# A change to a kernel

A Trainium2 kernel in raw Bass. Each change is traced through the code before it is run; then its result is given, and at the end why.

## The inputs

From the reference program:

~~~python
D_MODEL = 1024
BATCH = 1
SEQ = 512
DEPTH = 1
CHUNK = 64
N_META = 16
D_MIX = D_MODEL
HEAD_DIM = 64
LRU_WIDTH = D_MIX // 4
LRU_HEADS = LRU_WIDTH // HEAD_DIM
CONV_A = 4
LRU_C = 8.0
FOX_WIDTH = D_MIX // 2
FOX_HEADS = FOX_WIDTH // HEAD_DIM
Q_BLOCK = 128
RWKV_WIDTH = D_MIX - LRU_WIDTH - FOX_WIDTH
RWKV_HEADS = RWKV_WIDTH // HEAD_DIM
W_RANK = 64
A_RANK = 64
G_RANK = 128
V_RANK = 32
GN_EPS = 64e-5
A_COLS = 2 * LRU_WIDTH
B_COLS = 3 * FOX_WIDTH + FOX_HEADS
C_COLS = 3 * RWKV_WIDTH + W_RANK + A_RANK + G_RANK
D_IN = A_COLS + B_COLS + C_COLS
C_SPLITS = (RWKV_WIDTH, 2 * RWKV_WIDTH, 3 * RWKV_WIDTH, 3 * RWKV_WIDTH + W_RANK, 3 * RWKV_WIDTH + W_RANK + A_RANK)
D_FF = 2816
CONV_F = 3
EPS = 1e-6
DEPTH_2 = 2
GRID_W = 64
CTX_LEN = 256
A_Q_HEADS = 8
A_KV_HEADS = 2
A_GROUP = A_Q_HEADS // A_KV_HEADS
A_WINDOW = 128
A_BLOCK = 128
B_HEADS = 4
NA_ROWS = 8
NA_COLS = 16
C_CHANNELS = 256
C_CONV_WIDTH = 31
A_Q_W = A_Q_HEADS * HEAD_DIM
A_KV_W = A_KV_HEADS * HEAD_DIM
def setup_inputs(seed=0):
    out = dict(first_inputs(seed))
    for name, value in second_inputs(seed + 1).items():
        if name != "x":
            out[name + "_2"] = value
    return out
def setup_inputs(seed=0):
    import zlib
    import numpy as np
    out = dict(_drawn_inputs(seed))
    spreads = {}
    factors = {'lru_gate_a_b': 29.652,
     'lru_gate_x_b': 8.0,
     'rwkv_w_up': 8.0,
     'rwkv_ln_b': 5.088,
     'ctx_2': 7.267,
     'c_ctx_2': 2.995,
     'b_mod_2': 8.0,
     'a_sink_2': 42.024,
     'nat_bias_2': 64.0,
     'conv_b_2': 8.0,
     'conv_ln_g_2': 22.104,
     'conv_ln_b_2': 53.144}
    for name, (base, spread) in spreads.items():
        noise = np.random.default_rng([zlib.crc32(name.encode()), seed]).standard_normal(out[name].shape)
        drawn = base * np.exp(spread * noise) if base else spread * noise
        out[name] = jnp.asarray(drawn.astype(out[name].dtype))
    for name, factor in factors.items():
        out[name] = (out[name] * factor).astype(out[name].dtype)
    return out
~~~

## The kernel

This version passes the check below. Parts that the changes do not touch are left out, as marked.

~~~python
import collections
from contextlib import ExitStack
import numpy as np
import concourse.bass as bass
from concourse import mybir
F32 = mybir.dt.float32
ALU = mybir.AluOpType
ACT = mybir.ActivationFunctionType
AX = mybir.AxisListType
P = 128
D = 1024
KD = D // P
SEQ = 512
N_META = 16
T1 = SEQ + N_META
HALF1 = T1 // 2
HD = 64
BANK = 512
NEG = -1e30
LRU_W = 256
FOX_W = 512
FOX_HEADS = FOX_W // HD
# ... lines 23 to 25 left out
FT = D_FF // P
CH = 16
# ... lines 28 to 31 left out
RMS_EPS = 1e-6
CTX = 256
T2 = SEQ + CTX
NT2 = T2 // P
NTL = SEQ // P
LAYERS = 2
# ... lines 38 to 40 left out
N_EXP = 16
CAP_L = 2 * SEQ // N_EXP
CAP_C = 2 * CTX // N_EXP
# ... lines 44 to 50 left out
BIAS_ROWS = 2 * GRID_H - 1
BIAS_PAD = 128
RING = 8
LENT = (3, 4)
CHUNK = 2048
def constants():
    p = np.arange(P)
    f = np.float32
    parts = {}
    parts["ident"] = np.eye(P)
    parts["ones"] = np.ones((P, P))
    parts["fold"] = p[:, None] % 32 == np.arange(2)[None, :]
    parts["head_ones"] = (p[:, None] // HD == p[None, :] // HD)
    parts["causal"] = np.where(p[None, :] <= p[:, None], 0, -NEG)
    same = p[:, None] // CH == p[None, :] // CH
    upper = same & (p[:, None] < p[None, :])
    upper_in = same & (p[:, None] <= p[None, :])
    lower = same & (p[:, None] > p[None, :])
    parts["mask_u"] = np.concatenate([-1.0 * upper, 1.0 * upper], 1)
    parts["mask_o"] = np.concatenate([-1.0 * upper_in, 1.0 * upper_in], 1)
# ... lines 71 to 76 stand in the diff
    parts["token"] = p[:, None] + P * np.arange(NT2)[None, :]
    parts["band"] = np.concatenate([np.where(p[None, :] >= p[:, None], 0, -NEG), np.zeros((P, P + CTX)),
                                    np.where(p[None, :] <= p[:, None], 0, -NEG)], 1)
    rot = np.zeros((P, P))
    for m in range(P):
        first = (m % 32) < 16
        rot[m + 16 if first else m - 16, m] = -1.0 if first else 1.0
    parts["rot"] = rot
    n_freq = HD // 4
    inv = (f(10000.0) ** (-np.arange(n_freq, dtype=f) / f(n_freq))).astype(f)
    t = np.arange(SEQ)
    ang = np.zeros((P, SEQ), f)
    for m in range(P):
# ... lines 90 to 104 left out
        at, n = {}, 0
# ... lines 106 to 108 left out
        packed.append((np.ascontiguousarray(np.concatenate([np.asarray(parts[x], f) for x in names], 1)), at))
# ... lines 110 to 121 left out
    at, n = {}, 0
    for name in names:
        at[name] = n
# ... lines 125 to 128 left out
N_IN, N_OUT, N_UP, N_DOWN = 12, 4, FT, FT // 2
N_MOD, N_IN2, N_OUT2 = 24, 8, 4
N_DELTA = 4
N_FIRST = N_DELTA + 8
# ... lines 133 to 136 left out
        self.sem, self.base = sem, 0
    def of(self, n):
        return self.base + n
    def close(self, n):
        self.base += n
class Steps:
    def __init__(self, eng, sem):
        self.eng, self.sem, self.n = eng, sem, 0
# ... lines 145 to 147 left out
    def free(self, ins):
        ins.then_inc(self.sem, 1)
        self.n += 1
    def join(self):
        self.eng.wait_ge(self.sem, self.n)
    def tell(self, sem):
        self.join()
        self.eng.sem_inc(sem, 1)
class Stream:
    def __init__(self, ring, loaded, chunks, slots):
        self.loaded, self.chunks, self.slots = loaded, chunks, slots
# ... lines 159 to 162 left out
        self.limit = len(chunks)
        self.ahead, self.loads = [], None
        self.freed_by = {}
        self.before, self.turn = [], []
        last = {}
# ... lines 168 to 171 left out
    def take(self):
        self.taken += 1
        return self.taken - 1
    def lend(self, slot, ap, clear=None):
# ... lines 176 to 178 left out
    def slot(self, n):
        return self.home[self.slots[n]]
    def landed(self, n):
        return self.loaded[self.slots[n]], 16 * self.turn[n]
    def wait(self, eng, n):
        eng.wait_ge(*self.landed(n))
    def freed(self, n, sem, value):
        self.freed_by[n] = (sem, value)
    def issue(self, sp):
        for dst, src in self.ahead:
            sp.dma_start(dst, src).then_inc(self.loads, 16)
        self.ahead = []
# ... lines 191 to 205 left out
    out, at = [], 0
# ... lines 207 to 211 left out
def products(k, groups, evacuate, beside=None):
    nc = k.nc
    ready, free_v, free_s = k.sig["product"], k.sig["taken_v"], k.sig["taken_s"]
    places = groups[0]["places"]
    def turn(i):
        return i // 2 + 1
# ... lines 218 to 237 left out
        def _(dve):
            steps = k.steps(dve, "v")
            if beside:
                beside[0](dve, steps)
            for i in range(0, len(groups), 2):
                dve.wait_ge(ready.sem, ready.of(i + 1))
                finish(steps, free_v.sem, evacuate(k, "v", i, steps))
            dve.wait_ge(free_v.sem, free_v.of((len(groups) + 1) // 2))
        @block.scalar
        def _(act):
            steps = k.steps(act, "s")
            if beside:
                beside[1](act, steps)
            for i in range(1, len(groups), 2):
                act.wait_ge(ready.sem, ready.of(i + 1))
                finish(steps, free_s.sem, evacuate(k, "s", i, steps))
            if len(groups) > 1:
                act.wait_ge(free_s.sem, free_s.of(len(groups) // 2))
        @block.sync
        def _(sp):
            k.stream.issue(sp)
# ... lines 259 to 268 left out
def copy_out(k, who, out, src, scale=None, bias=None):
# ... lines 270 to 285 left out
    loads = k.sig["load"]
    with k.nc.Block() as block:
        @block.sync
        def _(sp):
            for dst, src in pairs:
                sp.dma_start(dst, src).then_inc(loads.sem, 16)
            k.stream.issue(sp)
            sp.wait_ge(loads.sem, loads.of(16 * len(pairs)))
    loads.close(16 * len(pairs))
def arrive(k, n):
    loads = k.sig["load"]
    with k.nc.Block() as block:
        @block.sync
        def _(sp):
            sp.wait_ge(loads.sem, loads.of(16 * n))
    loads.close(16 * n)
def to_channels(k, tiles, dst, scale, bias=None):
    groups, todo = [], []
    for src, n, at, which in tiles:
        for c in range(0, KD, 4):
            bank = len(groups) % 8
            groups.append(dict(places=8, tr=[(k.ps[0:P, bank, j * P:j * P + n], src[:, (c + j) * P:(c + j + 1) * P], n)
                                             for j in range(4)]))
            todo.append((bank, c, n, at, which))
    def take(k, who, i, steps):
        bank, c, n, at, which = todo[i]
        return [copy_out(k, who, dst[:, c + j, at:at + n], k.ps[:, bank, j * P:j * P + n],
                         scale(which, c + j), bias(which, c + j) if bias else None) for j in range(4)]
    products(k, groups, take)
# ... lines 315 to 319 left out
        self.chunks = [k.stream.take() for _ in range(N_MOD)]
    def multiply(self, pe, j, bank):
        k = self.k
        mm = None
# ... lines 324 to 335 left out
    def freed(self, j, sem, value):
        if j < N_MOD:
            self.k.stream.freed(self.chunks[j], sem, value)
# ... lines 339 to 352 left out
def attention(k, pairs, prob, modulation=None, before=None):
# ... lines 354 to 356 left out
    turned, pt_ready, out_ready, out_taken = sg["turned"], sg["pt"], sg["out"], sg["out_taken"]
    N = len(pairs)
    NB = len(prob)
    n_mod = Modulation.STEPS if modulation else 0
    assert n_mod <= N
    with ExitStack() as ctx:
        sb = k.alloc(ctx)
# ... lines 364 to 367 left out
        S = [k.psf[:, 2 * BANK * h:2 * BANK * (h + 1)] for h in range(2)]
# ... lines 369 to 373 left out
        with nc.Block() as block:
# ... lines 375 to 388 left out
                def turn(i):
                    u = pairs[i]
                    n, nt = u["n"], len(u["tiles"])
                    if i >= 1:
                        pe.wait_ge(pt_ready.sem, pt_ready.of(i))
                    for h in range(2):
                        pe.wait_ge(probs.sem, probs.of(2 * i + h + 1))
                        for t, (col, _) in enumerate(u["tiles"]):
                            mm = pe.transpose(T[0:u["turn"], h * nt + t, 0:n], prob[i % NB][0:n, h, col:col + u["turn"]],
                                              k.c("ident")[0:n, 0:n])
                    mm.then_inc(turned.sem, 1)
# ... lines 400 to 407 left out
                    for t, (_, kn) in enumerate(u["tiles"]):
# ... lines 409 to 424 left out
            def _(dve):
# ... lines 426 to 459 left out
                def take(i):
                    u = pairs[i]
                    dve.wait_ge(out_ready.sem, out_ready.of(i + 1))
                    steps.free(dve.tensor_copy(u["out"], O[:, 0:u["n"]]))
                    if i < n_mod:
                        modulation.collect(dve, steps, i, O)
                    steps.tell(out_taken.sem)
# ... lines 467 to 480 left out
            def _(act):
                def exps(i):
                    u = pairs[i]
                    n = u["n"]
                    for h in range(2):
                        act.wait_ge(maxed.sem, maxed.of(2 * i + h + 1))
                        pr = prob[i % NB][0:n, h, 0:full(u)]
                        act.activation(pr, pr, ACT.Exp, bias=nmin[0:n, i % 4, h:h + 1], scale=-1.0,
                                       accum_out=rsum[0:n, i % 4, h:h + 1]).then_inc(exped.sem, 1)
                def copies(i):
                    u = pairs[i]
                    nt = len(u["tiles"])
                    act.wait_ge(turned.sem, turned.of(i + 1))
                    if i >= 2:
                        act.wait_ge(out_ready.sem, out_ready.of(i - 1))
                    act.copy(probT[0:u["turn"], i % 2, 0:2 * nt, 0:u["n"]],
                             T[0:u["turn"], 0:2 * nt, 0:u["n"]]).then_inc(pt_ready.sem, 1)
# ... lines 498 to 505 left out
            def _(sp):
                k.stream.issue(sp)
# ... lines 508 to 511 left out
def token_tiles(src_x, src_meta):
    return [(src_meta, N_META, 0, 0)] + [(src_x[:, j, :], P, N_META + P * j, 0) for j in range(NTL)]
def rms_scale(k, jobs):
    nc = k.nc
    squared, rooted, meant = k.sig["squared"], k.sig["rooted"], k.sig["meant"]
    with ExitStack() as ctx:
        sb = k.alloc(ctx)
        junk = sb("junk", [P, 2, D])
        ssq = sb("ssq", [P, 8])
        root = sb("root", [P, 8])
        with nc.Block() as block:
            @block.scalar
            def _(act):
                def root_of(i):
                    n = jobs[i][2]
                    act.wait_ge(meant.sem, meant.of(i + 1))
                    act.activation(root[0:n, i:i + 1], ssq[0:n, i:i + 1], ACT.Sqrt).then_inc(rooted.sem, 1)
                for i, (x, out, n, gain, res) in enumerate(jobs):
                    if i >= 2:
                        act.wait_ge(squared.sem, squared.of(i - 1))
                    act.activation(junk[0:n, i % 2, :], x, ACT.Square,
                                   accum_out=ssq[0:n, i:i + 1]).then_inc(squared.sem, 1)
# ... lines 534 to 537 left out
            def _(dve):
                steps = k.steps(dve, "v")
                def scale(i):
                    x, out, n, gain, res = jobs[i]
                    dve.wait_ge(rooted.sem, rooted.of(i + 1))
# ... lines 543 to 548 left out
                for i, (x, out, n, gain, res) in enumerate(jobs):
                    dve.wait_ge(squared.sem, squared.of(i + 1))
                    dve.tensor_scalar(ssq[0:n, i:i + 1], ssq[0:n, i:i + 1], 1.0 / D, RMS_EPS, ALU.mult,
                                      ALU.add).then_inc(meant.sem, 1)
                    if i >= 1:
                        scale(i - 1)
                scale(len(jobs) - 1)
                steps.join()
            @block.sync
            def _(sp):
                k.stream.issue(sp)
    for s in (squared, rooted, meant):
        s.close(len(jobs))
def halves(ap):
    return ap.rearrange("p (h t) -> p h t", h=2)
# ... lines 564 to 596 stand in the diff
def delta_rule(k, hT, OT, mixed, forget):
    nc = k.nc
    GT = [(0, 1), (2, 3), (4,)]
    kap, bet, kti, rho, bend, kend, vv, G, bonusT = (mixed[:, i] for i in range(9))
    with ExitStack() as ctx:
        sb = k.alloc(ctx)
        Wend = sb("Wend", [P, 2, NCH])
        with ExitStack() as inner:
            mixer_inputs(k, k.alloc(inner), hT, OT, G, bonusT, kap, bet, kti, rho, bend, kend, vv, Wend, forget)
        k.stream.ahead = [(hT[:, 0:KD - 1, :].rearrange("p k t -> p (k t)"), k.spill[:, SPILL_Q:SPILL_K + 3 * T1])]
        X = sb("X", [P, 2, HD])
        modulation = Modulation(k, hT[:, KD - 1, 0:BANK].rearrange("p (a c) -> p a c", a=2), 0)
        with nc.Block() as block:
            @block.vector
            def _(dve):
                steps = k.steps(dve, "v")
                steps(dve.memset(X[:, :, :], 0.0))
            @block.scalar
            def _(act):
                steps = k.steps(act, "s")
                steps(act.activation(k.cond[:, :, :], k.cond[:, :, :], ACT.Silu))
        for tiles in GT:
            with ExitStack() as scope:
                chunk_group(k, k.alloc(scope), tiles, X, OT, kap, bet, kti, rho, bend, kend, vv, Wend, modulation)
SPILL_Q, SPILL_K, SPILL_V = 2 * T1, 6 * T1, 10 * T1
N_SPILL = SPILL_V + 5 * FOX_W
# ... lines 623 to 625 left out
def mixer_inputs(k, sb, hT, OT, G, bonusT, kap, bet, kti, rho, bend, kend, vv, Wend, forget):
    nc, c1, c, stream = k.nc, k.c1, k.c, k.stream
    ps = k.ps
    sg_ = k.sig
    ready, taken = sg_["product"], sg_["taken_s"]
    shifted, activated, summed, read_s, read_v = (sg_[n] for n in ("tokens_shifted", "low", "made", "moved", "taken_v"))
    decays, exps, squares, crossed = (sg_[n] for n in ("fine", "fin2", "meant", "meant2"))
    conved, forgot, logged, scaled, tanhed, doubled, rooted, mixed = (sg_[n] for n in (
# ... lines 634 to 641 left out
    a, sg, kk, tmp, norm = t1[:, 0:2, :], t1[:, 2:4, :], t1[:, 4:6, :], bonusT, cum
    r, kr, v = pc[:, 0:2, 1:], pc[:, 2:4, 1:], pc[:, 4:6, 1:]
    wt, at_, gt = pc[0:HD, 6, 1:], pc[HD:P, 6, 1:], pc[:, 7, 1:]
    flat = k.h1[:, :, :].rearrange("p t d -> p (t d)")
    PAD = 3
    ya, u, rg, ig = (flat[:, 2 * T1 * i:2 * T1 * (i + 1)].rearrange("p (g t) -> p g t", g=2) for i in range(4))
    at = 8 * T1
# ... lines 649 to 667 left out
    with nc.Block() as block:
        @block.tensor
        def _(pe):
            def project(i):
                n, j, kind, x = jobs[i]
                if n is not None and jobs[i - 1][0] != n:
                    stream.wait(pe, n)
                if i >= 2:
                    pe.wait_ge(taken.sem, taken.of(i - 1))
                bank = 2 * (i % 2)
                if kind == "v":
                    at, m = tokens[j]
                    s = stream.slot(n).rearrange("p (k c) -> p k c", k=KD)
                    for c_ in range(KD):
                        mm = pe.matmul(ps[0:m, bank, 0:256], hT[:, c_, at:at + m], s[:, c_, :], start=c_ == 0, stop=c_ == KD - 1,
                                       skip_group_check=True)
                else:
                    m = FOX_HEADS if kind == "forget" else P
                    lhs = (lambda c_: wf[:, c_, :]) if kind == "forget" else column_chunk(k, n, j)
# ... lines 687 to 691 left out
                if n is not None and (i + 1 == len(jobs) or jobs[i + 1][0] != n):
                    stream.freed(n, ready.sem, ready.of(i + 1))
# ... lines 694 to 936 left out
        def _(sp):
            stream.issue(sp)
# ... lines 939 to 951 left out
def chunk_group(k, sb, tiles, X, OT, kap, bet, kti, rho, bend, kend, vv, Wend, modulation):
    nc, c = k.nc, k.c
    ps = k.ps
# ... lines 955 to 970 left out
    made, moved, multiplied = k.sig["made"], k.sig["moved"], k.sig["multiplied"]
    def ts(t):
        return slice(P * t, P * t + (P if t < NTL else N_META))
    def steps_of(it):
# ... lines 975 to 1066 left out
        def dv9(dve):
            x = lambda bank: ps[:, b0 + bank, 0:2 * P].rearrange("p (g t) -> p g t", g=2)[:, :, 0:n]
            res = [dve.tensor_tensor(gT[:, it, :, 0:n], x(0), rho[:, :, ts(t)], ALU.add),
# ... lines 1070 to 1108 left out
    at = {x: i + 1 for i, x in enumerate(order)}
    with nc.Block() as block:
        @block.tensor
        def _(pe):
            for s, it in order:
                if s >= 1:
                    pe.wait_ge(moved.sem, moved.of(at[s - 1, it]))
                lists[it][s][0](pe).then_inc(made.sem, 1)
        @block.vector
        def _(dve):
            steps = k.steps(dve, "v")
            k.v_steps = steps
            for s, it in order:
                dve.wait_ge(made.sem, made.of(at[s, it]))
                for x in lists[it][s][1](dve):
                    steps.free(x)
                steps.tell(moved.sem)
    made.close(n_t * n_steps)
    moved.close(n_t * n_steps)
    chunks = [(it, ch) for it in range(n_t) for ch in range(ns[it] // CH)]
# ... lines 1129 to 1133 left out
        def _(pe):
            for i, (it, ch) in enumerate(chunks):
                pe.wait_ge(moved.sem, moved.of(i + 1))
                for p in range(2):
                    for g in range(2):
                        b = slice(HD * p, HD * p + HD)
                        mm = pe.matmul(ps[b, 2 * (i % 2) + p, g * HD:(g + 1) * HD], aT[b, it, g, ch, :], xs[b, g, i, :],
                                       start=True, stop=True, skip_group_check=True)
                mm.then_inc(made.sem, 1)
                if i < n_mod:
                    modulation.multiply(pe, first + i, ps[:, 4 + i % 2, :]).then_inc(multiplied.sem, 1)
                    modulation.freed(first + i, multiplied.sem, multiplied.of(i + 1))
        @block.sync
        def _(sp):
            k.stream.issue(sp)
# ... lines 1149 to 1169 left out
    with nc.Block() as block:
        @block.tensor
        def _(pe):
            for i, (it, ch) in enumerate(chunks):
                for p in range(2):
                    for g in range(2):
                        b = slice(HD * p, HD * p + HD)
                        mm = pe.matmul(ps[b, 2 * it + p, g * P + ch * CH:g * P + ch * CH + CH], xs[b, g, i, :],
                                       gT[b, it, g, ch * CH:ch * CH + CH], start=True, stop=True, skip_group_check=True)
            mm.then_inc(made.sem, 1)
        @block.vector
        def _(dve):
            steps = k.steps(dve, "v")
            dve.wait_ge(made.sem, made.of(1))
            for it in range(n_t):
                for p in range(2):
                    b = slice(HD * p, HD * p + HD)
                    n = ns[it]
                    x = ps[b, 2 * it + p, 0:2 * P].rearrange("p (g t) -> p g t", g=2)[:, :, 0:n]
                    steps.free(dve.tensor_tensor(OT[b, :, ts(tiles[it])], x, hT_[b, it, :, 0:n], ALU.add))
            steps.join()
    made.close(1)
def group_norm(k, sb, OT, bonusT, G, forget, decay):
    nc, c, c1, ps = k.nc, k.c, k.c1, k.ps
    sq = sb("sq", [P, 2, T1])
    eps = sb("eps", [P, 1])
    made, moved, spread, copied, rooted = (k.sig[n] for n in ("made", "moved", "product", "taken_s", "rooted"))
# ... lines 1197 to 1199 left out
    with nc.Block() as block:
        @block.tensor
        def _(pe):
            def head_sums(src, g):
# ... lines 1204 to 1206 left out
                mm.then_inc(made.sem, 1)
            def broadcast(i):
                h, half = i // 2, i % 2
                if i >= 4:
                    pe.wait_ge(copied.sem, copied.of(i - 3))
# ... lines 1212 to 1218 left out
            for g in range(2):
                pe.wait_ge(moved.sem, moved.of(g + 1))
# ... lines 1221 to 1224 left out
        def _(act):
            def copy(i):
                h, half = i // 2, i % 2
                act.wait_ge(spread.sem, spread.of(i + 1))
                act.copy(decay[:, h, half * HALF1:(half + 1) * HALF1], ps[:, 4 + i % 4, 0:HALF1]).then_inc(copied.sem, 1)
            for i in range(4):
                copy(i)
            act.wait_ge(moved.sem, moved.of(2))
            for g in range(2):
                act.wait_ge(made.sem, made.of(3 + g))
                act.activation(halves(sq[:, g, :]), sums(g), ACT.Sqrt, scale=1.0 / HD, bias=eps[:, :]).then_inc(rooted.sem, 1)
            for i in range(4, N):
                copy(i)
            act.wait_ge(copied.sem, copied.of(N))
        @block.vector
        def _(dve):
            steps = k.steps(dve, "v")
            steps.free(dve.memset(eps[:, :], GN_EPS))
            for g in range(2):
                x = OT[:, g, :]
                dve.wait_ge(made.sem, made.of(g + 1))
                steps(dve.scalar_tensor_tensor(halves(x), sums(g), -1.0 / HD, halves(x), ALU.mult, ALU.add))
                dve.tensor_tensor(sq[:, g, :], x, x, ALU.mult).then_inc(moved.sem, 1)
            for g in range(2):
                x, y = OT[:, g, :], sq[:, g, :]
                dve.wait_ge(rooted.sem, rooted.of(g + 1))
# ... lines 1251 to 1255 left out
        def _(sp):
            k.stream.issue(sp)
# ... lines 1258 to 1268 left out
def forgetting(k, qT, kT, v, decay, mixT):
# ... lines 1270 to 1272 left out
        at, n = place[t]
# ... lines 1274 to 1276 left out
        return work
    pairs = []
    for t in reversed(range(5)):
        at, n = place[t]
        width = at + n
        for hp in range(FOX_HEADS // 2):
            heads = [slice(HD * h, HD * h + HD) for h in range(2)]
            pairs.append(dict(n=n, width=width, sink=None, turn=P if t else N_META, before=None if hp else forbid(t),
                              scores=[[(0, qT[b, hp, at:at + n], kT[b, hp, 0:width])] for b in heads],
                              adds=[[(0, decay[0:n, 2 * hp + h, 0:width])] for h in range(2)],
                              tiles=[place[s] for s in range(t + 1)],
                              values=[[v[0:place[s][1], s, P * hp + HD * h:P * hp + HD * h + HD] for s in range(t + 1)]
                                      for h in range(2)],
                              out=mixT[:, 2 + hp, at:at + n]))
# ... lines 1291 to 1322 stand in the diff
        sb = k.alloc(ctx)
# ... lines 1324 to 1335 stand in the diff
        with nc.Block() as block:
            ready = k.sig["product"]
            @block.tensor
            def _(pe):
                for cc in range(N_DOWN):
                    n = k.stream.take()
                    k.stream.wait(pe, n)
                    s = k.stream.slot(n).rearrange("p (k c) -> p k c", k=2)
                    for kk in range(2):
                        f = 2 * cc + kk
                        for j in range(NTL):
                            for half in range(2):
                                mm = pe.matmul(k.ps[:, 2 * j + half, :], actT[:, f, P * j:P * j + P],
                                               s[:, kk, half * BANK:(half + 1) * BANK], start=f == 0, stop=f == FT - 1,
                                               skip_group_check=True)
                    mm.then_inc(ready.sem, 1)
                    k.stream.freed(n, ready.sem, ready.of(cc + 1))
            @block.sync
            def _(sp):
                k.stream.issue(sp)
        ready.close(N_DOWN)
        mo = sb("mo2", [P, NTL, D])
        arrive(k, 2)
        rms_scale(k, [(k.psf[:, D * j:D * j + D], mo[:, j, :], P, row[:, :], y[:, j, :]) for j in range(NTL)])
def feed_up(k, sb, hT, actT):
    nc, c1 = k.nc, k.c1
# ... lines 1362 to 1366 left out
    ready, copied, conved, gelued, mixed = (k.sig[x] for x in ("product", "taken_s", "fine", "low", "taken_v"))
    with nc.Block() as block:
        @block.tensor
        def _(pe):
            for j in range(FT):
                n = k.stream.take()
                k.stream.wait(pe, n)
                if j >= 2:
                    pe.wait_ge(copied.sem, copied.of(j - 1))
                for gv in range(2):
                    w = column_chunk(k, n, gv)
                    for c_ in range(KD):
                        for h in range(2):
                            mm = pe.matmul(k.ps[:, 4 * (j % 2) + 2 * gv + h, 0:HALF], w(c_),
                                           hT[:, c_, FIRST + h * HALF:FIRST + (h + 1) * HALF], start=c_ == 0, stop=c_ == KD - 1,
                                           skip_group_check=True)
                mm.then_inc(ready.sem, 1)
                k.stream.freed(n, ready.sem, ready.of(j + 1))
        @block.scalar
        def _(act):
# ... lines 1387 to 1391 left out
            for j in range(FT):
# ... lines 1393 to 1398 left out
                steps.tell(copied.sem)
# ... lines 1400 to 1404 left out
        def _(dve):
            steps = k.steps(dve, "v")
            def mix(j):
                dve.wait_ge(gelued.sem, gelued.of(j + 1))
                dve.tensor_tensor(actT[:, j, :], conv[:, j % 2, 0, :], conv[:, j % 2, 1, :],
                                  ALU.mult).then_inc(mixed.sem, 1)
            for j in range(FT):
                dve.wait_ge(copied.sem, copied.of(j + 1))
                if j >= 2:
                    dve.wait_ge(mixed.sem, mixed.of(j - 1))
# ... lines 1415 to 1424 left out
                dve.sem_inc(conved.sem, 1)
# ... lines 1426 to 1428 left out
            dve.wait_ge(mixed.sem, mixed.of(FT))
        @block.sync
        def _(sp):
            k.stream.issue(sp)
# ... lines 1433 to 1438 left out
        sb = k.alloc(ctx)
        const2 = sb("const2", [P, CONSTS[2][0].shape[1]])
        cols2 = sb("cols2", [P, LAYERS, NP2])
        at = {n: (const2, v) for n, v in CONSTS[2][1].items()}
        first, k.at = k.c, at
# ... lines 1444 to 1446 left out
        k.stream.ahead = [(const2[:, :], k.dram["const2"]), (cols2[:, :, :], k.dram["cols2"].rearrange("l p c -> p l c"))]
        norm_tiles(k, NT2, x, to_next=(by_token(b), by_channel_tile(a), k.mod[:, 0], 0))
# ... lines 1449 to 1460 left out
    ready, taken, meant, rooted = sg["product"], sg["taken_v"], sg["meant"], sg["rooted"]
    meant2, rooted2, normed, made, moved = sg["meant2"], sg["rooted2"], sg["normed"], sg["made"], sg["moved"]
# ... lines 1463 to 1469 left out
        sb = k.alloc(ctx)
# ... lines 1471 to 1513 left out
                def inverse(which, t, signal):
                    dve.wait_ge(signal.sem, signal.of(t + 1))
                    r = rstd[:, which, t:t + 1]
                    steps(dve.reciprocal(r, r))
                    return r
# ... lines 1519 to 1573 left out
                def _(pool):
                    for t in range(nt):
                        pool.wait_ge(normed.sem, normed.of(t + 1))
                        pool.dma_start(keep[P * t:P * t + P, :], u[:, t, :]).then_inc(sg["kept"].sem, 16)
            @block.sync
            def _(sp):
                k.stream.issue(sp)
                if store is not None:
                    for t in range(nt):
                        sp.wait_ge(normed.sem, normed.of(t + 1))
                        sp.dma_start(store(t), x[:, t, :]).then_inc(stored.sem, 16)
                    sp.wait_ge(stored.sem, stored.of(16 * nt))
# ... lines 1586 to 1601 left out
    made, moved, loads = k.sig["made"], k.sig["moved"], k.sig["load"]
# ... lines 1603 to 1608 left out
        def _(sp):
            for i in range(2):
                sp.dma_start(gb[:, i, :], k.dram["rows2"][l, i].partition_broadcast(P)).then_inc(loads.sem, 16)
            k.stream.issue(sp)
            sp.wait_ge(loads.sem, loads.of(32))
        @block.vector
        def _(dve):
            steps = k.steps(dve, "v")
            for i, (w, c_) in enumerate(todo):
                if i >= 2:
                    dve.wait_ge(made.sem, made.of(i - 1))
                gate = mod[:, 2 * KD + c_:2 * KD + c_ + 4, w:w + 1].to_broadcast([P, 4, P])
                dve.tensor_tensor(diag[:, i % 2, :, :], c("ident").unsqueeze(1).to_broadcast([P, 4, P]), gate,
                                  ALU.mult).then_inc(moved.sem, 1)
            for i, (w, c_) in enumerate(todo):
                dve.wait_ge(made.sem, made.of(i + 1))
                steps.free(dve.tensor_copy(grow[:, w, c_ * P:(c_ + 4) * P], k.ps[:, i, :]))
            steps.join()
        @block.tensor
        def _(pe):
            for i in range(len(todo)):
                pe.wait_ge(moved.sem, moved.of(i + 1))
                pe.matmul(k.ps[:, i, :], c("ones"), diag[:, i % 2, :, :].rearrange("p a q -> p (a q)"), start=True,
                          stop=True).then_inc(made.sem, 1)
# ... lines 1633 to 1636 left out
def layer(k, l, x, mod, a, b):
    last = l == LAYERS - 1
# ... lines 1639 to 1641 left out
    mixT = by_channel_tile(a)
    u = by_token(b)
    with ExitStack() as outer:
        z = k.alloc(outer)("z", [P, 2, conv_width(nq)])
        with ExitStack() as inner:
# ... lines 1647 to 1656 left out
            NB = 4
# ... lines 1658 to 1689 left out
        sbi = k.alloc(inner)
        gb = sbi("gb2", [P, 2, D])
        k.stream.ahead = [(gb[:, i, :], k.dram["rows2"][l, 2 + i].partition_broadcast(P)) for i in range(2)]
# ... lines 1693 to 1705 left out
    nc, c, c2, stream = k.nc, k.c, k.c2, k.stream
    ps, psf = k.ps, k.psf
    ready, taken, loads = k.sig["product"], k.sig["taken_s"], k.sig["load"]
# ... lines 1709 to 1718 left out
    scale = -HD ** -0.5
# ... lines 1720 to 1884 left out
        def _(sp):
            stream.issue(sp)
# ... lines 1887 to 1897 left out
    for half in range(2):
# ... lines 1899 to 1909 left out
    ctx = slice(SEQ, T2)
# ... lines 1911 to 1925 left out
        tiles = [(P * i, P) for i in range(len(order))]
# ... lines 1927 to 1947 left out
    chunks = [k.stream.take() for _ in range(N_OUT2)]
# ... lines 1949 to 1957 left out
        for c_ in range(KD):
# ... lines 1959 to 1963 left out
PAIR_CHUNKS = 24
def experts(k, sb, l, x, mod, ntq, moe, u, uT):
    nc, c, c2 = k.nc, k.c, k.c2
    ps, psf = k.ps, k.psf
    stream = k.stream
    PAIRS = N_EXP // 2
    C = int(ntq > NTL)
    PARTS = 1 + C
    G = C
# ... lines 1973 to 2007 left out
    silu, hid, htr, hts, yes, scat, added = (sg[n] for n in ("silu", "hid", "htr", "hts", "yes", "scat", "added"))
    chunks = [[stream.take() for _ in range(PAIR_CHUNKS)] for _ in range(PAIRS)]
# ... lines 2010 to 2047 left out
                def weights(kk):
                    return stream.slot(chunks[n][8 * m + kk]).rearrange("p (h a c) -> p h a c", h=2, a=2)
# ... lines 2050 to 2176 left out
            def add(n):
                for i in range(N_SC):
                    dve.wait_ge(scat.sem, scat.of(N_SC * n + i + 1))
                    y = moe[:, i // 2, (i % 2) * BANK:(i % 2 + 1) * BANK]
                    dve.tensor_tensor(y, y, ps[:, MISC + i % 2, :], ALU.add).then_inc(added.sem, 1)
# ... lines 2182 to 2238 left out
            def _(pool):
                pool.wait_ge(sg["kept"].sem, sg["kept"].of(0))
                for n in range(PAIRS):
                    pool.wait_ge(indexed.sem, indexed.of(n + 1))
                    if n >= 1:
                        pool.wait_ge(xs_turned.sem, xs_turned.of(PARTS * n))
                    pool.indirect_dma_start(rows[:, 0, :], None, k.rows[:, :],
                                            bass.IndirectOffsetOnAxis(index[:, 0:1], 0)).then_inc(fetched.sem, 16)
                    pool.indirect_dma_start(rows[0:HD, 1, :], None, k.rows[:, :],
                                            bass.IndirectOffsetOnAxis(index[0:HD, 1:2], 0)).then_inc(fetched.sem, 16)
        @block.sync
        def _(sp):
            stream.issue(sp)
# ... lines 2252 to 2264 left out
    made, moved, low = k.sig["made"], k.sig["moved"], k.sig["low"]
    ps = k.ps
    nx = sb("nx", [P, NT2])
    affT, work, one = (x[0:N_EXP, 0:T2] for x in spare[0:3])
# ... lines 2269 to 2277 left out
    parts = [(0, SEQ, CAP_L)] + ([(SEQ, CTX, CAP_C)] if ntq > NTL else [])
# ... lines 2279 to 2353 left out
        def _(sp):
            k.stream.issue(sp)
# ... lines 2356 to 2360 left out
SIGNALS = ["product", "taken_v", "taken_s", "load", "squared", "rooted", "meant", "meant2", "rooted2", "shifted", "normed", "scores", "row_max", "exp", "probs",
# ... lines 2362 to 2366 left out
    at = RING + sum(LENT[:l])
    return list(range(at, at + LENT[l]))
def slot_order(count, whole, moe_at):
    turn = collections.deque(range(RING))
# ... lines 2371 to 2373 left out
        for l, at in enumerate(moe_at):
# ... lines 2375 to 2381 left out
def program(nc, dram, out):
    k = Kernel()
    k.nc, k.dram, k.out = nc, dram, out
    with ExitStack() as ctx:
        k.ctx = ctx
        k.uid = 0
        def alloc(scope):
            def sb(name, shape, dt=F32):
                k.uid += 1
                return scope.enter_context(nc.sbuf_tensor(f"{name}_{k.uid}", shape, dt))
            return sb
        k.alloc = alloc
        sb = alloc(ctx)
        k.ps = ctx.enter_context(nc.psum_tensor("ps", [P, 8, BANK], F32))
        k.psf = k.ps[:, :, :].rearrange("p b c -> p (b c)")
        k.sig = {n: Signal(ctx.enter_context(nc.semaphore(n))) for n in SIGNALS}
        done = {w: Steps(None, ctx.enter_context(nc.semaphore("steps_" + w))) for w in ("v", "s", "g")}
        def steps(eng, who):
            done[who].eng = eng
            return done[who]
        k.steps = steps
# ... lines 2403 to 2405 left out
        chunks = w1[:N_FIRST] + wm[:N_MOD] + w1[N_FIRST:]
# ... lines 2407 to 2415 left out
        k.stream = Stream(ring, loaded, chunks, slots)
        k.stream.limit = k.whole_ring
        k.stream.loads = k.sig["load"].sem
        k.spill = nc.dram_tensor("spill", (P, N_SPILL), F32).ap()
# ... lines 2420 to 2425 left out
        k.h1 = sb("h1", [P, NT2, D])
# ... lines 2427 to 2504 left out
        cols2.append(np.concatenate([cc[n] for n in COLS2], 1))
        rows2.append(np.stack([a[n][l] for n in ("ln1_g_2", "ln1_b_2", "ln2_g_2", "ln2_b_2")]))
    bias = np.zeros((LAYERS, 4, BIAS_ROWS + 1, BIAS_PAD), f)
    lo = GRID_W - 1 - (NA_COLS - 1)
    bias[:, :, 1:, lo:lo + 2 * NA_COLS - 1] = a["nat_bias_2"]
    sent.update(w2=np.concatenate(w2), w_mod=np.concatenate([column_chunks(w) for w in a["w_mod_2"]]), cols2=np.stack(cols2), rows2=np.stack(rows2), bias=bias,
                ctx=a["ctx_2"][0].reshape(2, P, D).transpose(1, 0, 2),
                w_exp=expert_chunks(a["w_gate_2"], a["w_up_2"], a["w_down_2"]))
# ... lines 2513 to 2518 left out
    arrays, dram = {}, {}
    for name, a in sent.items():
        arrays["in_" + name] = a
        dram[name] = nc.dram_tensor("in_" + name, a.shape, mybir.dt.from_np(a.dtype), kind="ExternalInput").ap()
# ... lines 2523 to 2526 left out
~~~

## The check

Each version is built for the chip and then run in the instruction-level simulator with its race detector on. The run must end, and the outputs must be finite and agree with the reference within bounds. A version can fail by a data race, a semaphore race, a deadlock, NaN or inf, wrong values, a read of memory that it has not written, or a refusal by the build. The simulator fills memory that was never written with NaN and refuses most reads of bytes that still belong to an earlier tile.

## Change 1, to the kernel above

~~~diff
--- before.py
+++ after.py
@@ -71,6 +71,7 @@
     parts["mask_l"] = -1.0 * lower
     parts["chunk_of"] = (p[:, None] // CH == np.arange(CPT)[None, :])
     parts["eye_head"] = (p[:, None] % HD == np.arange(HD)[None, :])
+    parts["fold_meta"] = p[:, None] % 32 == N_META - 2 + np.arange(2)[None, :]
     parts["scan_keep"] = np.broadcast_to(np.arange(T1) % CH != 0, (P, T1))
     first_only = len(parts)
     parts["iota"] = np.broadcast_to(np.arange(CAP_L), (P, CAP_L))
@@ -564,33 +565,34 @@
 def first_block(k):
     nc = k.nc
     stream, c1 = k.stream, k.c1
-    with ExitStack() as ctx:
-        sb = k.alloc(ctx)
-        hT = sb("hT", [P, KD, T1])
-        OT = sb("OT", [P, 2, T1])
-        mixed = sb("mixed", [P, 9, 2, T1])
-        xt = k.h1
-        flat = xt[:, :, :].rearrange("p t d -> p (t d)")
-        forget = flat[0:FOX_HEADS, NT2 * D - T1:NT2 * D]
-        rms_scale(k, [(xt[0:N_META, NTL, :], xt[0:N_META, NTL, :], N_META, None, None)] +
-                  [(xt[:, j, :], xt[:, j, :], P, None, None) for j in range(NTL)])
-        to_channels(k, token_tiles(xt, xt[0:N_META, NTL, :]), hT, lambda w, c: c1("norm_mix_pre", c))
-        delta_rule(k, hT, OT, mixed, forget)
-        k.stream.limit = len(k.stream.chunks)
-        mixT = mixed[:, 0:3, :, :].rearrange("p a g t -> p (a g) t")
-        v = mixed[:, 3:6, :, :].rearrange("p a g t -> p (a g t)")[:, 0:5 * FOX_W].rearrange("p (t c) -> p t c", t=5)
-        decay = flat[:, 0:FOX_HEADS * T1].rearrange("p (h t) -> p h t", h=FOX_HEADS)
-        at = SPILL_K + 3 * T1
-        k.stream.ahead = [(hT[:, KD - 1, :], k.spill[:, at:at + T1]),
-                          (mixT[:, 0:2, :].rearrange("p g t -> p (g t)"), k.spill[:, 0:2 * T1]),
-                          (v[0:N_META, 0, :], k.spill[0:N_META, SPILL_V:SPILL_V + FOX_W]),
-                          (v[:, 1:5, :].rearrange("p t c -> p (t c)"), k.spill[:, SPILL_V + FOX_W:SPILL_V + 5 * FOX_W])]
-        with ExitStack() as scope:
-            group_norm(k, k.alloc(scope), OT, mixed[:, 8], mixed[:, 7], forget, decay)
-        arrive(k, 5)
-        forgetting(k, hT[:, 0:4, :], hT[:, 4:8, :], v, decay, mixT)
-        mix_out(k, sb, mixT, OT)
-    feed_forward(k)
+    with ExitStack() as outer:
+        hT = k.alloc(outer)("hT", [P, KD, T1])
+        with ExitStack() as ctx:
+            sb = k.alloc(ctx)
+            OT = sb("OT", [P, 2, T1])
+            mixed = sb("mixed", [P, 9, 2, T1])
+            xt = k.h1
+            flat = xt[:, :, :].rearrange("p t d -> p (t d)")
+            forget = flat[0:FOX_HEADS, NT2 * D - T1:NT2 * D]
+            rms_scale(k, [(xt[0:N_META, NTL, :], xt[0:N_META, NTL, :], N_META, None, None)] +
+                      [(xt[:, j, :], xt[:, j, :], P, None, None) for j in range(NTL)])
+            to_channels(k, token_tiles(xt, xt[0:N_META, NTL, :]), hT, lambda w, c: c1("norm_mix_pre", c))
+            delta_rule(k, hT, OT, mixed, forget)
+            k.stream.limit = len(k.stream.chunks)
+            mixT = mixed[:, 0:3, :, :].rearrange("p a g t -> p (a g) t")
+            v = mixed[:, 3:6, :, :].rearrange("p a g t -> p (a g t)")[:, 0:5 * FOX_W].rearrange("p (t c) -> p t c", t=5)
+            decay = flat[:, 0:FOX_HEADS * T1].rearrange("p (h t) -> p h t", h=FOX_HEADS)
+            at = SPILL_K + 3 * T1
+            k.stream.ahead = [(hT[:, KD - 1, :], k.spill[:, at:at + T1]),
+                              (mixT[:, 0:2, :].rearrange("p g t -> p (g t)"), k.spill[:, 0:2 * T1]),
+                              (v[0:N_META, 0, :], k.spill[0:N_META, SPILL_V:SPILL_V + FOX_W]),
+                              (v[:, 1:5, :].rearrange("p t c -> p (t c)"), k.spill[:, SPILL_V + FOX_W:SPILL_V + 5 * FOX_W])]
+            with ExitStack() as scope:
+                group_norm(k, k.alloc(scope), OT, mixed[:, 8], mixed[:, 7], forget, decay)
+            arrive(k, 5)
+            forgetting(k, hT[:, 0:4, :], hT[:, 4:8, :], v, decay, mixT)
+            mix_out(k, sb, mixT, OT, hT)
+        feed_forward(k, hT)
 def column_chunk(k, n, j):
     s = k.stream.slot(n).rearrange("p (k c) -> p k c", k=KD)
     return lambda c: s[:, c, j * P:(j + 1) * P]
@@ -1291,32 +1293,163 @@
     with ExitStack() as ctx:
         sb = k.alloc(ctx)
         attention(k, pairs, [sb("prob", [P, PROB])[:, :] for _ in range(3)])
-def mix_out(k, sb, mixT, OT):
-    nc = k.nc
+def mix_out(k, sb, mixT, OT, hT):
+    nc, c, c1, ps, psf, stream = k.nc, k.c, k.c1, k.ps, k.psf, k.stream
     y = k.h1
+    SEEN = 2
+    tiles = [(N_META - SEEN, SEEN, NTL)] + [(N_META + P * j, P, j) for j in range(NTL)]
+    E = len(tiles)
     lhs = lambda c_, at, n: (mixT[:, c_, at:at + n] if c_ < 6 else OT[:, c_ - 6, at:at + n])
-    tiles = [(N_META + P * j, P, j) for j in range(NTL)] + [(0, N_META, NTL)]
-    groups, where = [], []
-    for half in range(2):
-        a, b = k.stream.take(), k.stream.take()
-        s = [k.stream.slot(x).rearrange("p (k c) -> p k c", k=4) for x in (a, b)]
-        for at, n, j in tiles:
-            i = len(groups)
-            groups.append(dict(places=8, needs=[a, b] if j == 0 else [], last=[a, b] if j == NTL else [],
-                               mm=[(k.ps[0:n, i % 8, :], lhs(c_, at, n), s[c_ // 4][:, c_ % 4, :], c_ == 0, c_ == KD - 1)
-                                   for c_ in range(KD)]))
-            where.append((j, n, half))
-    mo = sb("mo", [P, 5, D])
-    def take(k, who, i, steps):
-        j, n, half = where[i]
-        return copy_out(k, who, mo[0:n, j, half * BANK:(half + 1) * BANK], k.ps[0:n, i % 8, :])
     row = sb("row", [P, D])
-    k.stream.ahead = [(row[:, :], k.dram["rows1"][0].partition_broadcast(P)), (y[:, 0:NTL, :], k.dram["x"]),
-                      (y[0:N_META, NTL, :], k.dram["meta"])]
-    products(k, groups, take)
-    arrive(k, 3)
-    rms_scale(k, [(mo[0:n, j, :], mo[0:n, j, :], n, row[0:n, :], y[0:n, j, :]) for _, n, j in tiles])
-def feed_forward(k):
+    part = sb("part", [P, 2, BANK])
+    scaled = sb("scaled", [P, 2, D])
+    un = sb("un", [P, 2, D])
+    junk = sb("junk", [P, D])
+    ssq = sb("ssq", [P, 2, E])
+    eps = sb("eps", [P, 1])
+    made, copied, taken, rooted, summed = (k.sig[n] for n in ("made", "low", "taken_v", "rooted", "added"))
+    rescaled, normed, turned, moved_v, moved_s = (k.sig[n] for n in ("fine", "normed", "turned", "moved", "taken_s"))
+    loads = k.sig["load"]
+    stream.ahead = [(row[:, :], k.dram["rows1"][0].partition_broadcast(P)), (y[:, 0:NTL, :], k.dram["x"]),
+                    (y[0:SEEN, NTL, :], k.dram["meta"][N_META - SEEN:N_META])]
+    chunks = [stream.take() for _ in range(N_OUT)]
+    def weights(half, c_):
+        return stream.slot(chunks[2 * half + c_ // 4]).rearrange("p (k c) -> p k c", k=4)[:, c_ % 4, :]
+    def bank_of(e):
+        return 4 if e == 0 else 2 * ((e - 1) % 2)
+    def turned_bank(e):
+        return 4 + 2 * ((e + 1) % 2)
+    with nc.Block() as block:
+        @block.tensor
+        def _(pe):
+            def project(e):
+                at, n, j = tiles[e]
+                if e >= 3:
+                    pe.wait_ge(taken.sem, taken.of(e - 1))
+                for half in range(2):
+                    for c_ in range(KD):
+                        mm = pe.matmul(ps[0:n, bank_of(e) + half, :], lhs(c_, at, n), weights(half, c_), start=c_ == 0,
+                                       stop=c_ == KD - 1, skip_group_check=True)
+                mm.then_inc(made.sem, 1)
+            def turn(e):
+                n = tiles[e][1]
+                pe.wait_ge(normed.sem, normed.of(e + 1))
+                if e == 1:
+                    pe.wait_ge(taken.sem, taken.of(1))
+                if e >= 2:
+                    pe.wait_ge(moved_v.sem, moved_v.of(e - 1))
+                    pe.wait_ge(moved_s.sem, moved_s.of(e - 1))
+                for c_ in range(KD):
+                    mm = pe.transpose(ps[:, turned_bank(e) + c_ // 4, (c_ % 4) * P:(c_ % 4) * P + n],
+                                      un[0:n, e % 2, c_ * P:(c_ + 1) * P], c("ident")[0:n, 0:n])
+                mm.then_inc(turned.sem, 1)
+            for n in chunks:
+                stream.wait(pe, n)
+            for half in range(2):
+                for c_ in range(KD):
+                    q = 32 * (c_ % 4)
+                    mm = pe.matmul(ps[q:q + 32, 6 + half, :], lhs(c_, 0, 32), weights(half, c_), start=c_ < 4, stop=c_ >= 4,
+                                   skip_group_check=True)
+            mm.then_inc(made.sem, 1)
+            pe.wait_ge(copied.sem, copied.of(1))
+            for half in range(2):
+                mm = pe.matmul(ps[0:SEEN, 4 + half, :], c("fold_meta"), part[:, half, :], start=True, stop=True,
+                               skip_group_check=True)
+            mm.then_inc(made.sem, 1)
+            project(1)
+            project(2)
+            turn(0)
+            turn(1)
+            project(3)
+            turn(2)
+            project(4)
+            for n in chunks:
+                stream.freed(n, made.sem, made.of(E + 1))
+            turn(3)
+            turn(4)
+        @block.scalar
+        def _(act):
+            steps = k.steps(act, "s")
+            def root(which, e, src):
+                n = tiles[e][1]
+                q = ssq[0:n, which, e:e + 1]
+                steps(act.activation(junk[0:n, :], src, ACT.Square, accum_out=q))
+                act.activation(q, q, ACT.Sqrt, scale=1.0 / D, bias=eps[0:n, :]).then_inc(rooted.sem, 1)
+            def norm(e):
+                n, j = tiles[e][1], tiles[e][2]
+                act.wait_ge(made.sem, made.of(e + 2))
+                root(0, e, psf[0:n, bank_of(e) * BANK:(bank_of(e) + 2) * BANK])
+                act.wait_ge(summed.sem, summed.of(e + 1))
+                root(1, e, y[0:n, j, :])
+                act.wait_ge(rescaled.sem, rescaled.of(e + 1))
+                if e >= 2:
+                    act.wait_ge(turned.sem, turned.of(e - 1))
+                act.activation(un[0:n, e % 2, :], y[0:n, j, :], ACT.Identity, scale=ssq[0:n, 1, e:e + 1]).then_inc(normed.sem, 1)
+            def move(e):
+                at, n, j = tiles[e]
+                act.wait_ge(turned.sem, turned.of(e + 1))
+                for i in range(4):
+                    steps.free(act.activation(hT[:, 4 + i, at:at + n], ps[:, turned_bank(e) + 1, i * P:i * P + n], ACT.Identity,
+                                              scale=c1("norm_ffn_pre", 4 + i)))
+                steps.tell(moved_s.sem)
+            steps(act.activation(eps[:, :], k.one, ACT.Identity, scale=RMS_EPS))
+            act.wait_ge(made.sem, made.of(1))
+            steps.free(act.copy(part[:, :, :], ps[:, 6:8, :]))
+            steps.tell(copied.sem)
+            norm(0)
+            norm(1)
+            norm(2)
+            move(0)
+            move(1)
+            norm(3)
+            move(2)
+            norm(4)
+            move(3)
+            move(4)
+        @block.vector
+        def _(dve):
+            steps = k.steps(dve, "v")
+            def inverse(which, e):
+                q = ssq[0:tiles[e][1], which, e:e + 1]
+                dve.wait_ge(rooted.sem, rooted.of(2 * e + which + 1))
+                return dve.reciprocal(q, q), q
+            def add(e):
+                n, j = tiles[e][1], tiles[e][2]
+                x, q = inverse(0, e)
+                steps(x)
+                src = psf[0:n, bank_of(e) * BANK:(bank_of(e) + 2) * BANK]
+                steps(dve.scalar_tensor_tensor(scaled[0:n, e % 2, :], src, q, row[0:n, :], ALU.mult, ALU.mult))
+                dve.sem_inc(taken.sem, 1)
+                dve.tensor_tensor(y[0:n, j, :], scaled[0:n, e % 2, :], y[0:n, j, :], ALU.add).then_inc(summed.sem, 1)
+                inverse(1, e)[0].then_inc(rescaled.sem, 1)
+            def move(e):
+                at, n, j = tiles[e]
+                dve.wait_ge(turned.sem, turned.of(e + 1))
+                gain = c1("norm_ffn_pre", 0, 4).unsqueeze(2).to_broadcast([P, 4, n])
+                src = ps[:, turned_bank(e), :].rearrange("p (k t) -> p k t", k=4)[:, :, 0:n]
+                dve.tensor_tensor(hT[:, 0:4, at:at + n], src, gain, ALU.mult).then_inc(moved_v.sem, 1)
+            dve.wait_ge(loads.sem, loads.of(48))
+            add(0)
+            add(1)
+            add(2)
+            move(0)
+            move(1)
+            add(3)
+            move(2)
+            add(4)
+            move(3)
+            move(4)
+            dve.wait_ge(moved_v.sem, moved_v.of(E))
+        @block.sync
+        def _(sp):
+            stream.issue(sp)
+    loads.close(48)
+    made.close(E + 1)
+    copied.close(1)
+    rooted.close(2 * E)
+    for s in (taken, summed, rescaled, normed, turned, moved_v, moved_s):
+        s.close(E)
+def feed_forward(k, hT):
     nc, c1 = k.nc, k.c1
     y = k.h1
     with ExitStack() as ctx:
@@ -1324,12 +1457,6 @@
         actT = sb("actT", [P, FT, SEQ])
         with ExitStack() as inner:
             sbi = k.alloc(inner)
-            hT = sbi("hT2", [P, KD, T1])
-            with ExitStack() as i2:
-                un = k.alloc(i2)("un", [P, 5, D])
-                rms_scale(k, [(y[0:N_META, NTL, :], un[0:N_META, NTL, :], N_META, None, None)] +
-                          [(y[:, j, :], un[:, j, :], P, None, None) for j in range(NTL)])
-                to_channels(k, token_tiles(un, un[0:N_META, NTL, :]), hT, lambda w, c: c1("norm_ffn_pre", c))
             feed_up(k, sbi, hT, actT)
         row = sb("row2", [P, D])
         k.stream.ahead = [(row[:, :], k.dram["rows1"][1].partition_broadcast(P)), (y[:, NTL:NT2, :], k.dram["ctx"])]
~~~

### Trace

1. The hunks.
- Constants: `parts["fold_meta"]`, two columns, is placed before `first_only`.
- `first_block`: `hT` moves to an outer scope and is passed to `mix_out` and `feed_forward`.
- `mix_out`: now one block on PE, ACT, DVE and SP. It uses banks 0 to 7, new tiles `part`, `scaled`, `un`, `junk`, `ssq`, `eps`, and signals made, low, taken_v, rooted, added, fine, normed, turned, moved, taken_s, load.
- `feed_forward`: `hT2`, `un`, the `rms_scale` into `un` and `to_channels` are gone.

2. Does the fold pick the right tokens? Matmul c_ writes `ps[q:q + 32, 6 + half, :]` with q = 32*(c_ % 4), so quadrant q holds the sums of c_ and c_+4 for tokens 0..31. `start=c_ < 4` opens each quadrant once per bank. The PSUM page makes the zero region one bank by the written quadrants, so c_=1 does not clear quadrant 0. `fold_meta[p, i]` is 1 where p % 32 = 14+i, which sums four partials for tokens 14 and 15. This matches `tiles[0] = (14, 2, NTL)`. Start partitions 0, 32, 64, 96 are legal column tiles, and all rows are K=128, so different row tiles never share a bank.

3. Are tokens 0..31 of `mixT` and `OT` written? `mixT[:, 0:2]` comes from the spill, awaited by `arrive(k, 5)`. Rows 2 to 5 come from `out=mixT[:, 2 + hp, at:at + n]` over all five places, and `OT` from the delta rule and norm. They are.

4. Chunks: four are taken at once, index `2 * half + c_ // 4`, the same order as the old a, b per half. Four fit in RING = 8. PE waits for all, and they are freed at `made.of(E + 1)` = 6. Increments on made are partial 1, fold 2, project(1..4) 3 to 6. `made.close(6)` agrees. Project(4) is the last reader, so 6 is the right value. SP may wait on 6 inside this block, which nothing there needs from SP except `ahead`, issued first.

5. Loads: three DMAs give 48, and DVE waits `loads.of(48)`, the full total. The readers of `row` are on DVE, and ACT reads y only after `summed`. The y bytes overlay `decay`, whose readers sit in the earlier attention block. `y[0:2, NTL, :]` takes meta rows 14 and 15.

6. Banks. Projection: e=0 in 4,5; e=1 in 0,1; e=2 in 2,3; e=3 in 0,1; e=4 in 2,3. Turned: e=0 in 6,7; 1 in 4,5; 2 in 6,7; 3 in 4,5; 4 in 6,7.
- Fold writes 4,5 while ACT has finished copying 6,7 (`copied.of(1)`).
- turn(0) overwrites 6,7 after the same wait.
- turn(1) overwrites 4,5 after `taken.of(1)`. Does ACT's Square on 4,5 still run? DVE's add(0) waits for rooted 1, which follows that Square through `steps`.
- project(3) waits `taken.of(2)`, project(4) `taken.of(3)`: the tiles e=1 and e=2 respectively.
- turn(2) waits moved_v 1 and moved_s 1; turn(4) waits 3 of each, so move(2) has left 6,7.
During moves DVE reads the lower bank of the pair and ACT the upper, never the same bank. ACT's next Square on a projection bank starts on a bank that DVE is not reading, because `summed.of(e+1)` was awaited first. No collision.

7. Does `taken` fire too early? `dve.sem_inc(taken.sem, 1)` is a sequencer instruction, which the PSUM page warns is no completion signal. It follows `steps(scalar_tensor_tensor)`. The lines of `__call__` are left out; `group_norm` consumes results right behind `steps(...)`, and its contrast with `free` shows that it waits. The increment then comes after completion.

8. Deadlock walk. PE runs partial, fold, project 1, project 2, turn 0, turn 1, project 3, turn 2, project 4, turn 3, turn 4. ACT norm(0) needs made 2, given by the fold, and summed 1, rescaled 1, given by add(0). norm(2) needs made 4 and `turned.of(1)`; turn(0) needs only normed 1. ACT move(0), move(1) need turned 2, with normed 2 and taken 1 present. norm(3) needs made 5, whose project(3) needs taken 2. ACT move(2) needs turned 3: turn(2) needs normed 3 and moves of 0, done. norm(4) needs made 6, whose project(4) needs taken 3 from add(2), and turned 3. move(3) needs turn(3): normed 4 and moved 2. move(4) needs turn(4): normed 5, moved 3. DVE has the matching order, add 0, 1, 2, move 0, 1, add 3, move 2, add 4, move 3, 4. Each wait has its increment earlier.

9. Data reuse. `un[e % 2]` at e=2 waits turned 1, at e=4 turned 3: the prior reader is turn(e-2), count e-1. `scaled[e % 2]`: add(e) ends after rooted 2e+2, which ACT gives only past summed e+1, so its reader is complete before add(e+2). `junk` is rewritten only after `steps`. `ssq` columns: accum, `steps`, Sqrt, rooted 2e+1, reciprocal, `steps(x)`, use; the second column goes through `rescaled` to ACT. The same-engine hazard that the VectorE page warns of is thus covered at q and at `scaled`. `eps` is written under `steps` before its first use.

10. Closing counts: rooted 10, others 5, low 1, load 48. Increments: two roots for each of five tiles, one of each other per tile. They agree. Each signal has one incrementing engine.

11. Values. y becomes mixer output * rstd * row + y, and `un` is y times its own rstd; the gain is applied in the moves, channels 0..3 on DVE, 4..7 on ACT. Same math as before. `hT` columns 0..13 now keep old k/q data. Who reads them? `feed_up` reads from `FIRST`, whose definition is left out; CONV_F = 3 needs two earlier tokens, and a separate `HALF` beside `HALF1` is consistent with 14 and 257. Meta rows of y are later overwritten by `ctx`, so the lost 14 rows have no printed reader.

12. Legality. The `scalar_tensor_tensor` has one PSUM tensor; the DVE move has one PSUM input and a broadcast gain. `k.one` and the third argument of `c1` are defined in left-out lines; no guess is made. All SBUF inputs start at partition 0.

13. Space. `mix_out`: 16896+4224+38016 for hT, OT, mixed, plus 4096+4096+8192+8192+4096+40+4 = 87852 bytes. Feed down now: 16896+45056+4096+16384 plus rms scratch 8256 = 90688. The old feed-forward norm was 45056+16896+20480+8256 = 90688. The printed peak there does not rise; only the 8 constant bytes are new.

14. Do removed blocks drop a wait? `feed_up` reads `hT` after `moved_v.of(E)` and ACT's joined `tell`, so both halves are complete. Weighing it all: no fault appears. The riskiest new access is turn(1) over banks 4,5, closed by `pe.wait_ge(taken.sem, taken.of(1))`. What remains is hidden definitions (`FIRST`, `k.one`, `c1`). The forecast is a pass.

Verdict before the run: it passes the check (chance of passing: 88 in 100).

### Result

The version passed the check. It also gave the right result on a Trainium2 chip.

## Why change 1 passed

A near version failed with a data race:

~~~text
RaceCondition: Single-core race (core 0)
READ(eps_59) without proper synchronization with prior op WRITE(eps_59) which is DVE instruction #679, but this READ is only synchronized with DVE instructions through #678.
Prior Instruction I-4406 : DVE Memset out=[dt.float32@eps_59_set:[[1, 128], [1, 1]]] mode=Const constant=897988541  update:S[steps_v]++1
Current Instruction I-4319 : ACT Activation wait:S[steps_s]>=28 out=[dt.float32@ssq_58_set:[[10, 2], [1, 1]]] in=[dt.float32@ssq_58_set:[[10, 2], [1, 1]], dt.float32@eps_59_set:[[1, 2], [1, 1]], 0.0009765625, 0] func=ActivationFunctionType.Sqrt  update:S[rooted]++1
~~~

From that version to this one:

~~~diff
--- before.py
+++ after.py
@@ -1393,4 +1393,5 @@
                                               scale=c1("norm_ffn_pre", 4 + i)))
                 steps.tell(moved_s.sem)
+            steps(act.activation(eps[:, :], k.one, ACT.Identity, scale=RMS_EPS))
             act.wait_ge(made.sem, made.of(1))
             steps.free(act.copy(part[:, :, :], ps[:, 6:8, :]))
@@ -1428,5 +1429,4 @@
                 src = ps[:, turned_bank(e), :].rearrange("p (k t) -> p k t", k=4)[:, :, 0:n]
                 dve.tensor_tensor(hT[:, 0:4, at:at + n], src, gain, ALU.mult).then_inc(moved_v.sem, 1)
-            steps(dve.memset(eps[:, :], RMS_EPS))
             dve.wait_ge(loads.sem, loads.of(48))
             add(0)
~~~

The easiest place to break is ACT's first `Sqrt` in `root(0, 0, ...)`, which reads `eps` as its bias. Up to there ACT waits only for `made` and its own steps, and PE reaches those counts through the chunk loads and `copied`, which ACT itself feeds. No DVE result of this block lies in that chain.

The line that keeps it right is `steps(act.activation(eps[:, :], k.one, ACT.Identity, scale=RMS_EPS))`. Writer and readers are then on one engine, and the step count orders them.

The near version instead had `steps(dve.memset(eps[:, :], RMS_EPS))`. Its message names exactly that pair: DVE Memset I-4406, which increments `steps_v`, and ACT Activation I-4319 with func Sqrt, which waits for `steps_s` only. The read is synchronized with DVE through #678, and the memset is #679. The two-partition operand fits tile 0 (`SEEN = 2`). Its second root would already follow `summed`, which DVE raises after the memset, so this is the first root.

The deciding rule, from the code and the message: `steps` on DVE orders nothing for ACT, and a cross-engine reader needs a wait that descends from the write. The overview page agrees that engines synchronize only through semaphores.

The trace in hindsight. The forecast was right. Step 9 decided it with "`eps` is written under `steps` before its first use", though it did not say that writer and reader are both ACT, which is the point the near version breaks. Step 8's order of waits and step 6's banks recount correctly.

Step 10 says "others 5"; `made` closes at `E + 1`, 6, as step 4 had it. Steps 7 and 9 rest on the left-out body of `Steps.__call__`, inferred from its use. Steps 11 and 12 leave `FIRST`, `k.one` and the third argument of `c1` open; the clean run and right values settle them for this case, and the chip run gave the right result too.

To carry over. When separate blocks are fused into one, check each small constant tile such as a bias: its writer must be on the reader's engine under its step count or an explicit drain, or the reader needs a wait that descends from the write.
